# A change to a kernel

A Trainium2 kernel in raw Bass. Each change is traced through the code before it is run; then its result is given, and at the end why.

## The inputs

From the reference program:

~~~python
D_MODEL = 1024
BATCH = 1
SEQ = 256
DEPTH = 2
GRID_W = 64
CTX_LEN = 256
EPS = 1e-6
A_WIDTH = 512
A_CONV = 3
B_HEADS = 4
B_DK = 128
B_DV = 128
B_CONV = 3
B_CHUNK = 64
B_QK = B_HEADS * B_DK
B_VW = B_HEADS * B_DV
IN_EVEN = 3 * A_WIDTH + 2 * B_QK + 2 * B_VW + 4 * B_HEADS
MIX_EVEN = A_WIDTH + B_VW
C_HEADS = 8
C_Q_LORA = 384
C_KV_LORA = 256
C_NOPE = 128
C_ROPE = 64
C_VDIM = 128
C_QBLOCK = 128
IN_ODD = C_Q_LORA + C_KV_LORA + C_ROPE
MIX_ODD = C_HEADS * C_VDIM
ROPE_BASE = 10000.0
P_HEADS = 8
P_NKEYS = 128
P_NEXP = P_NKEYS * P_NKEYS
P_DKEY = 128
P_TOPK = 16
P_BLOCK = 128
N_EVEN = (DEPTH + 1) // 2
N_ODD = DEPTH // 2
kernel_name = 'hybrid_conv_deltanet_mla_peer_dit'
~~~

The reference program's inputs, by name, type and shape:

~~~text
x: float32 [1, 256, 1024]
c: float32 [1, 1024]
ctx: float32 [1, 256, 1024]
c_ctx: float32 [1024]
w_mod: float32 [2, 1024, 6144]
b_mod: float32 [2, 6144]
norm1: float32 [2, 1024]
norm2: float32 [2, 1024]
ev_w_in: float32 [1, 1024, 3600]
ev_a_conv: float32 [1, 3, 512]
ev_qkv_conv: float32 [1, 3, 1536]
ev_a_log: float32 [1, 2, 4]
ev_dt_bias: float32 [1, 2, 4]
ev_o_norm: float32 [1, 128]
ev_w_out: float32 [1, 1024, 1024]
od_w_in: float32 [1, 1024, 704]
od_q_norm: float32 [1, 384]
od_kv_norm: float32 [1, 256]
od_w_uq: float32 [1, 384, 1536]
od_w_ukv: float32 [1, 256, 2048]
od_w_out: float32 [1, 1024, 1024]
p_w_q: float32 [2, 1024, 1024]
p_keys: float32 [2, 8, 2, 128, 64]
p_u: float32 [2, 16384, 1024]
p_v: float32 [2, 16384, 1024]
norm_f: float32 [1024]
~~~

## The kernel

This version passes the check below. Parts that the changes do not touch are left out, as marked.

~~~python
from contextlib import ExitStack
import numpy as np
import concourse.bass as bass
from concourse import mybir
F32 = mybir.dt.float32
U32 = mybir.dt.uint32
ALU = mybir.AluOpType
ACT = mybir.ActivationFunctionType
AX = mybir.AxisListType.X
P = 128
D = 1024
KT = D // P
# ... lines 13 to 20 left out
PH = 8
# ... lines 22 to 39 left out
        self.sem = sem
# ... lines 41 to 46 left out
    def mark(self, ins, event):
        assert self.events[self.done] == event, (self.events[self.done], event)
        self.done += 1
        ins.then_inc(self.sem, 1)
class Steps:
    def __init__(self, eng, sem):
        self.eng, self.sem, self.n = eng, sem, 0
# ... lines 54 to 70 left out
def blank(n):
    for _ in range(n):
        yield
SECOND_CHUNK = 8
def both_chunks(chunk, s):
    def later(q):
        yield from blank(SECOND_CHUNK)
        yield from chunk(q)
# ... lines 79 to 89 left out
def beside(main, rest, part=lambda n: None):
    n = N_COLUMNS
    for i, _ in enumerate(y for y in main if y is not PART):
        for _ in range(2):
# ... lines 94 to 100 left out
def qkv_groups(s, g):
    if s:
        yield from blank(2)
# ... lines 104 to 116 left out
def rest_groups(s, g):
# ... lines 118 to 123 left out
        g.append(("bg", s, j))
        yield
    for t in (2 * s, 2 * s + 1):
# ... lines 127 to 132 stand in the diff
        yield
        for n in ("D", "KK", "QK"):
            g.extend((n, q, d) for d in range(2))
# ... lines 136 to 148 left out
    yield from both_chunks(chunk, s)
    if s == 0:
        g += [("ybT", 0), ("out0", 0, 0), ("out0", 0, 1), ("ybT", 1), ("out0", 1, 0)]
        g += [("ht", "p0", 0, h) for h in range(2)] + [("out0", 1, 1), ("q0a",)]
        g += [("ht", "p0", 1, h) for h in range(2)] + [("s0", 0, 0), ("q0b",), ("q0", 0, 2)]
# ... lines 154 to 160 stand in the diff
        g += [("s0", t, 3) for t in tiles]
    yield from blank(N_COLUMNS)
EARLY_TILES = (0, 1, 2)
# ... lines 164 to 167 left out
FIXED_BANK |= {("sc", HC + i): bank for i, bank in enumerate((0, 1, 2, 3, 1, 2, 2, 3))}
FIXED_BANK |= {("pT", HC + i): bank for i, bank in enumerate((0, 1, 0, 3, 3, 1, 2, 3))}
FIXED_BANK |= {("oT", p): bank for p, bank in enumerate((0, 0, 0, 1))}
FIXED_BANK |= {("s1", 2, 1, p): bank for p, bank in enumerate((1, 2))}
# ... lines 172 to 197 left out
def late_groups(g):
# ... lines 199 to 201 left out
    g += units("sc", 2) + units("pT", 1) + [("s1", 2, 1, p) for p in range(2)] + [("oT", 1)]
    g += units("pT", 2) + units("sc", 3) + [("oT", 2)] + units("pT", 3) + [("oT", 3)]
    g += [("out1", 3, 0), ("out1", 3, 1)] + pair(2, 2) + pair(2, 3)
# ... lines 205 to 210 stand in the diff
    first = [("ht", "m0", t, h) for t in (0, 1) for h in range(2)]
    for stages in (qkv_groups(0, first),):
        whole(stages)
    beside(mixer_groups(0, first), rest_groups(0, first))
    for names in WOVEN:
# ... lines 216 to 221 stand in the diff
    late_groups(second)
    return first + second
MODS = [(0, c) for c in (0, 2, 1, 3, *range(4, 12))] + [(1, c) for c in range(12)]
N_COLUMNS = 4
ROWS = 8
# ... lines 227 to 229 left out
    for _ in stages:
# ... lines 231 to 241 left out
def weight_loads():
    mods = [(("mod", i, c), ("mod", i, c)) for i, c in MODS]
    w_in = w_in_loads()
    loads = mods[:2] + w_in[:1] + mods[2:N_COLUMNS] + w_in[1:]
    places = list(FIRST_PLACES)
    loads += mods[N_COLUMNS:]
    loads += [(("w_out0", 0, c), ("out0", 1, c)) for c in range(2)]
# ... lines 249 to 251 left out
    loads += [(("w_out0", 1, c), ("out0", 3, c), c) for c in range(2)]
    loads += [(("w_q0", 1, c), ("q0", 1, 4 * c + 3), c) for c in range(2)]
    return loads
def build(nc, T, out):
    with ExitStack() as ctx:
        def sb(name, shape, dt=F32):
            return ctx.enter_context(nc.sbuf_tensor(name, shape, dt))
        def sem(name):
            return ctx.enter_context(nc.semaphore(name))
# ... lines 261 to 264 left out
        small = sb("small", [P, 1024])
# ... lines 266 to 289 left out
        mods = nc.dram_tensor("mods", (2, 2, 6, D), F32, kind="Internal").ap()
# ... lines 291 to 311 left out
        def mixer_memory(s):
# ... lines 313 to 332 left out
            if s == 0:
                m |= {"yb": area(15360, 4, 256), "kdK": area(12288, 2, 512), "R": [area(16384, 2, 512), area(5120, 2, 512)],
                      "tmp": [area(18432, 2, 512), area(6144, 2, 512)], "gate": area(19456, D),
                      "rows": area(8192, 2, 512), "modbc": area(0, 2, D), "hT": area(22528, KT, 256),
                      "qT": area(20480, PH, 256), "keys": area(12288, PH, 256), "osq": area(0, 2, 512)}
            else:
                w = lambda at, *shape: area(at, *shape, of=wring)
                m |= {"yb": area(20480, 4, 256), "kdK": w(10752, 2, 512), "R": [w(8192, 2, 512), w(5120, 2, 512)],
                      "tmp": [w(9216, 2, 512), w(6144, 2, 512)], "gate": w(8192, D),
                      "rows": w(9216, 2, 512), "modbc": w(10240, 2, D), "hT": w(8192, KT, 256),
# ... lines 343 to 351 left out
        peer_gate = area(10240, 2, D, of=wring)
# ... lines 353 to 391 left out
        peer_gate1 = area(5120, D, of=wring)
        gain_f = area(4096, D, of=wring)
        final = [area(21504, D), area(22528, D)]
        sT = small[:, 0:16]
        ab = small[:, 16:80].rearrange("p (t c) -> p t c", t=NTOK)
        ssq = small[:, 80:104]
        rstd = small[:, 104:128]
        alog = small[:, 128:136]
        dtb = small[:, 136:144]
        nexpa = small[:, 144:152]
        gdec = small[:, 152:184].rearrange("p (t c) -> p t c", t=NTOK)
        g1 = small[:, 184:216].rearrange("p (t c) -> p t c", t=NTOK)
        g2 = small[:, 216:248].rearrange("p (t c) -> p t c", t=NTOK)
# ... lines 405 to 410 stand in the diff
        def decay_to(d, t):
            at = 8 * d + 4 * (t % 2)
# ... lines 413 to 419 left out
        ossq = small[:, 376:392]
        orst = small[:, 392:408]
        lssq = small[:, 408:416]
        lrst = small[:, 416:424]
        smax = small[:, 424:440]
        nsmax = small[:, 440:456]
        ssum = small[:, 456:472]
        srec = small[:, 472:488]
        new_max, all_max, all_nmax, max_diff, alpha, new_sum, all_sum, all_rec, alpha_rec = (
            small[:, 840 + HC * i:840 + HC * i + HC] for i in range(9))
        sTin = small[:, 488:504]
        eps_col = small[:, 504:505]
        ogain = small[:, 512:640]
        GROUPS = group_names()
        N_FIRST = GROUPS.index(WOVEN[0][0])
        product = Order(sem("product_done"), GROUPS)
# ... lines 436 to 441 stand in the diff
        consts_landed = sem("consts_landed")
        ident_landed = sem("identity_landed")
# ... lines 444 to 449 left out
        bc_names = [("g0", 0), ("g0", 1), ("p0", 0), ("p0", 1), ("keys0", 0), ("keys0", 1),
                    ("m1",), ("lat",), ("g1",), ("p1",), ("keys1",), ("pg0",), ("pg1",), ("nf",)]
        bc_landed = {n: sem("landed_" + "_".join(map(str, n))) for n in bc_names}
        act_steps = sem("act_steps")
        dve_steps = sem("dve_steps")
        norm_events = ([(n, t) for s in range(2) for n in ("m0", "p0") for t in (2 * s, 2 * s + 1)]
# ... lines 456 to 492 left out
        x_ready = Order(sem("x_ready"), [("m0", t) for t in range(NTOK)] + [("p0", t) for t in range(NTOK)]
# ... lines 494 to 543 left out
        def out_bank(pe, name):
            bank, before = place_of[name]
            if before:
                pe.wait_ge(bank_free[bank], before)
            return ps[:, bank, :]
        def in_bank(eng, name):
            eng.wait_ge(product.sem, product.count(name))
            return ps[:, bank_of(name), :]
        def free_bank(ins, name):
            ins.then_inc(bank_free[bank_of(name)], 1)
        def taken(eng, name):
            bank, before = place_of[name]
            eng.wait_ge(bank_free[bank], before + 1)
# ... lines 557 to 572 left out
        def load_weight(sp, name, src):
# ... lines 574 to 578 left out
            sp.dma_start(weight_slot(slot), src).then_inc(w_landed[slot], 16)
# ... lines 580 to 582 left out
        def load_half(sp, i):
# ... lines 584 to 586 left out
            else:
                sp.wait_ge(product.sem, product.count((("out0", 1, 1), ("q0", 0, 3))[i // 2]))
            src = T["ev_w_in"][c][:, 2048 * half:2048 * half + 2048]
            sp.dma_start(half_slot(i), src).then_inc(half_landed[i % 4], 16)
# ... lines 591 to 634 left out
        def norm_act(act, stage, t, dst, first):
            e = ssq_ready.count((stage, t)) - 1
            act.wait_ge(*first)
# ... lines 638 to 640 left out
        def norm_act_halves(act, stage, t, dst, half, whole_x):
            e = ssq_ready.count((stage, t)) - 1
            first, eps = small[:, 960:961], small[:, 961:962]
# ... lines 644 to 650 left out
        def norm_dve(dve, step, stage, t, dst, gain, shift):
# ... lines 652 to 656 left out
            if shift is not None:
                step(last)
                last = nc.vector.tensor_tensor(dst, dst, shift, ALU.add)
            h_ready.mark(last, (stage, t))
        def norm_pe(pe, stage, t, src):
            pe.wait_ge(h_ready.sem, h_ready.count((stage, t)))
            for half in range(2):
                name = ("ht", stage, t, half)
                bank = out_bank(pe, name)
                for j in range(4):
                    c = 4 * half + j
                    last = nc.tensor.transpose(bank[:, j * P:(j + 1) * P], src[:, c * P:(c + 1) * P], const(IDENT))
                product.mark(last, name)
        def norm_take(eng, copy, stage, t, half, slot, dst=None):
            bank = in_bank(eng, ("ht", stage, t, half))
            free_bank(copy((hT if dst is None else dst)[:, 4 * half:4 * half + 4, tok(slot)], bank.rearrange("p (k t) -> p k t", k=4)),
                      ("ht", stage, t, half))
        def norm_scale_dve(dve, t, dst, stage="m0"):
# ... lines 675 to 677 left out
            h_ready.mark(nc.vector.tensor_scalar(dst, x[:, t, :], rstd[:, e:e + 1], None, ALU.mult), (stage, t))
# ... lines 679 to 710 left out
        def residual_half(dve, product_name, stage, t, c, gate, rows):
            cols = slice(512 * c, 512 * c + 512)
            bank = in_bank(dve, (product_name, t, c))
            free_bank(nc.vector.tensor_tensor(rows[:, c, :], bank, gate[:, cols], ALU.mult), (product_name, t, c))
# ... lines 715 to 719 left out
        def wait_stored(eng, n):
            for m in (n - 1, n):
                eng.wait_ge(rows_stored[m % 2], 32 * (m // 2 + 1))
        def mixer_dma(sp, s):
            m = MEM[s]
            last = 2 * s + 1
            if s == 1:
# ... lines 727 to 740 stand in the diff
                sp.wait_ge(h_ready.sem, h_ready.count(("p0", last)))
            else:
# ... lines 743 to 748 stand in the diff
            tiles = (2 * s, 2 * s + 1)
            def take_score(t, j):
                free_bank(copy(m["score"][:, t - 2 * s, 2 * j:2 * j + 2, :],
                               in_bank(act, ("s0", t, j)).rearrange("p (h n) -> p h n", h=2)), ("s0", t, j))
            def chunk(q):
# ... lines 754 to 763 left out
                yield from blank(3)
# ... lines 765 to 782 left out
                yield from blank(4)
# ... lines 784 to 789 left out
                yield from blank(2)
            yield from both_chunks(chunk, s)
            act.wait_ge(s_ready.sem, s_ready.count((2 * s + 1, 1)))
            act.wait_ge(product.sem, product.count(("dS", 2 * s + 1, 1)))
            for i, t in enumerate(tiles):
# ... lines 795 to 800 left out
            def take_yb(t):
                free_bank(copy(m["yb"][:, :, tok(t - tiles[0])], heads(in_bank(act, ("ybT", t)))), ("ybT", t))
            if s == 0:
                yield
                norm = lambda t: norm_act(act, "p0", t, m["hx2"][:, t, :], (x_ready.sem, x_ready.count(("m0", t))))
# ... lines 806 to 809 left out
                norm_take(act, copy, "p0", 0, 0, 0, m["hT"])
                norm(1)
                free_bank(copy(m["qT"][:, 0:2, tok(0)], two_heads(("q0a",))), ("q0a",))
                for half in range(2):
                    norm_take(act, copy, "p0", 1, half, 1, m["hT"])
# ... lines 815 to 819 left out
                        take_score(h % 2, (h - 2) // 2)
                yield
                return
# ... lines 823 to 830 stand in the diff
            yield
            for i, t in enumerate(tiles):
                norm_take(act, copy, "p0", t, 0, i, m["hT"])
                yield
            for _ in range(WEIGHT_STAGES):
                yield
            for h in range(PH):
                free_bank(copy(m["qT"][:, h, :], in_bank(act, ("q0", s, h))[:, 0:256]), ("q0", s, h))
                if h >= 2 and h % 2 == 0:
                    take_score(tiles[0], h // 2 - 1)
                yield
            take_score(tiles[0], 3)
            yield
        def mixer_dve(dve, s):
            V, step = nc.vector, dve_step
            m = MEM[s]
            tiles = (2 * s, 2 * s + 1)
# ... lines 848 to 858 left out
            def chunk(q):
# ... lines 860 to 880 left out
                for d in range(2):
                    taken(dve, ("KK", q, d))
                    b4 = beta[:, unit(q, d), 4 * d:4 * d + 4].unsqueeze(2).broadcast_to((P, HB, HALF))
# ... lines 884 to 985 left out
            yield from both_chunks(chunk, s)
            yield
            for i, t in enumerate(tiles):
# ... lines 989 to 1000 left out
            if s == 0:
                dve.wait_ge(bc_landed["g0", s], 16)
                dve.wait_ge(bc_landed["p0", s], 16)
                def residual(t, c):
                    residual_half(dve, "out0", "m0", t, c, m["gate"], m["rows"])
                def norm(t):
                    norm_dve(dve, step, "p0", t, m["hx2"][:, t, :], m["modbc"][:, 1, :], m["modbc"][:, 0, :])
# ... lines 1008 to 1011 left out
                norm_take(dve, V.tensor_copy, "p0", 0, 1, 0, m["hT"])
# ... lines 1013 to 1016 left out
                first_ranks_dve(RANKS[0:2])
                yield
# ... lines 1019 to 1031 stand in the diff
            yield
            yield
            for i, t in enumerate(tiles):
                norm_take(dve, V.tensor_copy, "p0", t, 1, i, m["hT"])
                yield
            for _ in range(WEIGHT_STAGES):
                yield
            for h in range(PH):
                if h >= 2 and h % 2:
                    take_score(tiles[1], h // 2 - 1)
                yield
            take_score(tiles[1], 3)
            yield
        def accumulate(dst, pairs, first=True, last=True):
# ... lines 1046 to 1051 stand in the diff
            tiles = (2 * s, 2 * s + 1)
            def by_head(name, lhsT, rhs, op=M):
                bank = out_bank(pe, name)
                for h in range(HB):
                    dst = bank[:, h * P:(h + 1) * P]
                    last = (M(dst, lhsT(h), rhs(h), start=True, stop=True) if op is M else TR(dst, lhsT(h), rhs(h)))
# ... lines 1058 to 1060 left out
            def by_block(name, lhsT, rhs, plus=None):
                bank = over_blocks(out_bank(pe, name))
                for u in range(2 * HB):
                    for i in range(2):
                        dst, c = bank[rows_of(i), u, :], rows_of(i)
                        last = M(dst, lhsT[c, u, :], rhs[c, u, :], start=True, stop=plus is None)
                        if plus is not None:
                            last = M(dst, block_ident_(i), plus[c, u, :], start=False, stop=True)
# ... lines 1069 to 1077 left out
            def scores(t, j):
                pe.wait_ge(bc_landed["keys0", s], 16)
# ... lines 1080 to 1087 left out
            def first_scores():
                w = [weights(pe, ("w_out0", s, c)).rearrange("p (k n) -> p k n", k=KT) for c in range(2)]
                pe.wait_ge(ya_ready, 2)
                def from_a(t, c):
                    accumulate(out_bank(pe, ("out0", t, c)), [(m["ya"][:, k, tok(t)], w[c][:, k, :]) for k in range(4)],
                               True, False)
                def from_b(t, c):
                    taken(pe, ("ybT", t))
                    product.mark(accumulate(ps[:, bank_of(("out0", t, c)), :],
                                            [(m["yb"][:, k, tok(t)], w[c][:, 4 + k, :]) for k in range(4)], False, True),
                                 ("out0", t, c))
                def turn_b(t):
                    pe.wait_ge(yb_ready.sem, yb_ready.count(t))
                    by_head(("ybT", t), lambda h: m["oacc"][:, t, h * P:(h + 1) * P], ident, TR)
                def first_queries(t, name):
                    wq = weights(pe, ("w_q0", s, 0)).rearrange("p (k n) -> p k n", k=KT)
                    for half in range(2):
                        taken(pe, ("ht", "p0", t, half))
# ... lines 1106 to 1215 left out
            yield from both_chunks(chunk, s)
# ... lines 1217 to 1220 left out
                yield
                return
            for i, t in enumerate(tiles):
# ... lines 1224 to 1230 stand in the diff
                taken(pe, ("ybT", t))
                for c in range(2):
                    w = weights(pe, ("w_out0", s, c)).rearrange("p (k n) -> p k n", k=KT)
                    bank = out_bank(pe, ("out0", t, c))
# ... lines 1235 to 1239 left out
                    product.mark(last, ("out0", t, c))
# ... lines 1241 to 1243 left out
            for i, t in enumerate(tiles):
                norm_pe(pe, "p0", t, m["hx2"][:, i, :])
                yield
            for _ in range(WEIGHT_STAGES):
                yield
            for t in tiles:
                for half in range(2):
                    taken(pe, ("ht", "p0", t, half))
            for h in range(PH):
# ... lines 1253 to 1258 left out
                if h >= 2:
                    scores(tiles[h % 2], h // 2 - 1)
                yield
            for t in tiles:
# ... lines 1263 to 1271 left out
        def woven_heads_pe(pe):
            m = MEM[0]
            for names in WOVEN:
                for name in names:
                    if name[0] == "q0":
                        first_query_of_head(pe, name[2])
                        continue
                    t, j = name[1:]
                    bank = out_bank(pe, name)
                    for k in range(2):
                        h = 2 * j + k
                        taken(pe, ("q0", 0, h))
                        last = nc.tensor.matmul(bank[:, 256 * k:256 * k + 256], m["qT"][:, h, tok(t)], m["keys"][:, h, :],
                                                start=True, stop=True)
                    product.mark(last, name)
                yield
        def woven_heads_act(act):
            copy, m = nc.scalar.copy, MEM[0]
            for names in WOVEN:
                for name in names:
                    if name[0] == "q0":
                        free_bank(copy(m["qT"][:, name[2], :], in_bank(act, name)[:, 0:256]), name)
                        continue
                    t, j = name[1:]
                    free_bank(copy(m["score"][:, t, 2 * j:2 * j + 2, :],
                                   in_bank(act, name).rearrange("p (h n) -> p h n", h=2)), name)
                yield
# ... lines 1299 to 1331 left out
        def qkv_pe(pe, s):
            M = nc.tensor.matmul
            h = MEM[s]["hT0"]
            tiles = (2 * s, 2 * s + 1)
# ... lines 1336 to 1389 left out
        def qkv_act(act, s):
# ... lines 1391 to 1395 left out
            if s:
                act.wait_ge(product.sem, product.count(("q0", 0, 7)))
                for i, t in enumerate((2, 3)):
# ... lines 1399 to 1448 left out
        def qkv_dve(dve, s):
# ... lines 1450 to 1456 left out
            if s:
                yield
                for i, t in enumerate((2, 3)):
# ... lines 1460 to 1462 left out
                for t in (2, 3):
                    modulated_dve(dve, s, t)
# ... lines 1465 to 1470 stand in the diff
                                        op0=ALU.mult, op1=ALU.min))
            dve.sem_inc(sp_dve, 1)
# ... lines 1473 to 1497 left out
            step(V.scalar_tensor_tensor(out=gdec[:, at, :], in0=g1[:, at, :], scalar=-1.0,
                                        in1=nexpa.unsqueeze(1).broadcast_to(across), op0=ALU.mult, op1=ALU.mult))
# ... lines 1500 to 1508 left out
        def rest_pe(pe, s):
            h = MEM[s]["hT0"]
            for b in range(4):
                bank = out_bank(pe, ("ga", s, b))
                for i in range(2):
                    w = w_in_block(pe, s, 1 + i, b)
                    last = accumulate(bank[:, 256 * i:256 * i + 256], [(w[:, k, :], h[:, k, :]) for k in range(KT)])
                    if i == 0:
                        yield
                product.mark(last, ("ga", s, b))
                yield
            for j in range(2):
                bank = out_bank(pe, ("bg", s, j))
                for i in range(2):
                    w = w_in_block(pe, s, 0, 2 * j + i)
                    last = accumulate(bank[:, 256 * i:256 * i + 256], [(w[:, k, :], h[:, k, :]) for k in range(KT)])
                    if i == 0:
                        yield
                product.mark(last, ("bg", s, j))
                yield
            for i in range(2):
                t = 2 * s + i
                bank = out_bank(pe, ("z", t))
                for half in range(2):
                    if s == 0:
                        w = weights(pe, ("w_in", 6))[:, 2048 * half:2048 * half + 2048]
                    else:
                        w = half_weights(pe, 6, half)
                    w = w.rearrange("p (k n) -> p k n", k=4)
                    last = accumulate(bank, [(h[:, 4 * half + k, tok(i)], w[:, k, :]) for k in range(4)],
                                      half == 0, half == 1)
                    if half == 0:
                        yield
                product.mark(last, ("z", t))
                yield
        def rest_act(act, s):
            A_, copy = nc.scalar.activation, nc.scalar.copy
            m = MEM[s]
            def scaled(b):
                taken(act, ("ga", s, b))
                xa_conv.mark(A_(m["ya"][:, b, :], m["u"][:, b % 2, :], ACT.Copy, scale=conv_w[:, b, 1:2]), (s, b))
            for b in range(4):
                yield
                if b >= 2:
                    taken(act, ("ga", s, b - 2))
                gate_taken.mark(copy(m["cg"][:, b % 2, :], in_bank(act, ("ga", s, b))[:, 0:256]), (s, b))
                if b >= 1:
                    scaled(b - 1)
                yield
            yield
            scaled(3)
            yield
            yield from blank(2)
            for t in (2 * s, 2 * s + 1):
                yield
                free_bank(A_(m["z"][:, t % 2, :], in_bank(act, ("z", t)), ACT.Silu), ("z", t))
                yield
# ... lines 1566 to 1629 left out
        def mod_dve(dve, n):
# ... lines 1631 to 1633 left out
            row = mod_row[n % ROWS]
            V.tensor_tensor(row, ps[:, 6 + n % 2, 0:P], row, ALU.add).then_inc(mod_taken, 1)
# ... lines 1636 to 1657 left out
        def first_block(block):
            @block.sync
            def _(sp):
# ... lines 1661 to 1670 left out
                sp.dma_start(small[:, 672:800], T["w_ab"]).then_inc(w_ab_landed, 16)
# ... lines 1672 to 1689 left out
            def _(pool):
# ... lines 1691 to 1699 left out
                pool.dma_start(alog, T["a_log"].partition_broadcast(P)).then_inc(consts_landed, 16)
                pool.dma_start(dtb, T["dt_bias"].partition_broadcast(P)).then_inc(consts_landed, 16)
                pool.dma_start(ogain, T["o_norm"].partition_broadcast(P)).then_inc(consts_landed, 16)
# ... lines 1703 to 1748 left out
            def _(pe):
# ... lines 1750 to 1760 left out
                first = first_half_pe(pe)
# ... lines 1762 to 1810 left out
        for n, (gk, slot) in enumerate(RING_SLOT.items()):
# ... lines 1812 to 1846 left out
        def head_act(act, G, par, rank_next, between=lambda: None):
            act.wait_ge(ranked, G + 1)
            for j in range(len(groups_of(G))):
                if j in STAGE_AT:
                    between()
# ... lines 1852 to 1872 left out
            dve.wait_ge(peer_straight, T_ + 1)
        def last_gate(T_):
# ... lines 1875 to 1881 stand in the diff
                else:
                    dve.wait_ge(product.sem, product.count(("q1", 3, 3)))
# ... lines 1884 to 1926 left out
        def head_pe(pe, G, between=lambda: None):
            for j, ks in enumerate(groups_of(G)):
                if j in STAGE_AT:
                    between()
# ... lines 1931 to 1950 left out
        def rank_dve(G, par):
# ... lines 1952 to 1981 left out
            step(V.tensor_tensor(onehot[:, :, :, :], iota16[:, :].unsqueeze(1).unsqueeze(1).broadcast_to(across),
                                 pos_ab[:, :, :].unsqueeze(3).broadcast_to(across), ALU.is_equal))
            yield
            step(V.tensor_tensor(onehot[:, :, :, :], onehot[:, :, :, :],
                                 top_idx[:, :, :].unsqueeze(2).broadcast_to(across), ALU.mult))
# ... lines 1987 to 2004 left out
        def rank_steps(rank, first, last):
            for _ in range(first, last):
                next(rank)
        def head_dve(dve, G, place, rank_next, rank_after, between=lambda starts: None, sum_before=lambda: None):
            for k in range(TOPK):
# ... lines 2010 to 2017 left out
                if k % GRP == GRP - 1:
                    between(k // GRP in STAGE_AT)
                else:
                    between(False)
# ... lines 2022 to 2031 left out
        def heads_dve(dve, heads, between=lambda starts: None, at_head=lambda G: None):
            first, last = heads[0] // PH, heads[-1] // PH
            ranks = {G: RANKS[G] for G in heads}
            for G in heads:
                T_ = G // PH
                at_head(G)
                head_dve(dve, G, tile_place(T_), ranks.get(G + 1), ranks.get(G + 2), between,
                         (lambda: tile_sum_dve(dve, T_ - 1, tile_place(T_ - 1))) if T_ > first and G % PH == 0
# ... lines 2040 to 2043 left out
        def tile_place(T_):
            return hx2[:, T_, :] if T_ < NTOK else hx2_1[T_ - 2]
        def first_ranks_dve(ranks):
# ... lines 2047 to 2058 stand in the diff
        def weave(stages):
            return lambda: next(stages, None)
        def behind(*parts):
            yield
            for stages in parts:
                yield from stages
        def in_turn(*parts):
            for stages in parts:
                yield from stages
        def by_part(stages):
# ... lines 2069 to 2071 left out
            def between(starts):
# ... lines 2073 to 2078 left out
            return between
        EARLY_AT = (2 * PH + 1, 3 * PH + 1)
        def weave_at(G):
            return sum(G >= first for first in EARLY_AT)
        def load_late(sp, name, dst, src):
            sp.dma_start(dst, src).then_inc(late_landed[name], 16)
# ... lines 2085 to 2125 left out
        def rope(dve, dst, src, t, nh, tmp, last_read=None):
# ... lines 2127 to 2193 left out
        def early_pe(pe, tiles):
            sums_copied(pe, max(tiles))
            for t in tiles:
                if t == 0:
                    pe.wait_ge(bc_landed["m1",], 32)
# ... lines 2199 to 2218 left out
        def early_act(act, tiles):
            copy = nc.scalar.copy
            for t in tiles:
                if t == 0:
                    free_bank(copy(small[:, 800:832], in_bank(act, ("mcol",))[:, 0:32]), ("mcol",))
                norm_act(act, "m1", t, xn[t], (x_ready.sem, x_ready.count(("p0", max(t, 1)))))
# ... lines 2225 to 2243 left out
        def early_dve(dve, tiles):
            dve.wait_ge(bc_landed["lat",], 48)
# ... lines 2246 to 2347 left out
        def part_act(act):
            copy = nc.scalar.copy
            yield from blank(BLANK_QUERIES + 1)
# ... lines 2351 to 2371 left out
        def part_dve(dve, head_now):
            V = nc.vector
            yield from blank(BLANK_QUERIES)
            rope_queries(dve, 2)
            yield from blank(4)
# ... lines 2377 to 2391 left out
        def sums_and_mixer(block):
            table = T["experts0"]
            @block.sync
            def _(sp):
# ... lines 2396 to 2402 left out
                sp.dma_start(lat_gain[:, 0:QL], T["q_norm"].partition_broadcast(P)).then_inc(bc_landed["lat",], 16)
                sp.dma_start(lat_gain[:, QL:QL + KVL], T["kv_norm"].partition_broadcast(P)).then_inc(bc_landed["lat",], 16)
                sp.dma_start(rope_cs, T["rope"]).then_inc(bc_landed["lat",], 16)
                wait_stored(sp, len(MODS) - 1)
                for s in range(2):
                    sp.dma_start(mod_rows1[16 * s:16 * s + 16], mods[1, s, 0:2].rearrange("v (k p) -> (v k) p", p=P)).then_inc(
                        bc_landed["m1",], 16)
# ... lines 2410 to 2414 left out
            @block.gpsimd
            def _(pool):
# ... lines 2417 to 2423 stand in the diff
                    if G % PH == PH - 1:
# ... lines 2425 to 2431 stand in the diff
            @block.vector
            def _(dve):
                head = [0]
                weaves = [by_part(behind(woven_heads_dve(dve), qkv_dve(dve, 1), rest_dve(dve, 1), mixer_dve(dve, 1))),
                          by_part(behind(early_dve(dve, (0, 1)))), by_part(behind(early_dve(dve, (2,)), part_dve(dve, lambda: head[0])))]
# ... lines 2437 to 2446 left out
        def unit_scores_pe(pe, p):
# ... lines 2448 to 2450 left out
            for i, u in enumerate(pair_of(p)):
# ... lines 2452 to 2477 left out
        def unit_outputs_pe(pe, p):
            bank = out_bank(pe, ("oT", p))
            for i, u in enumerate(pair_of(p)):
# ... lines 2481 to 2488 left out
        def second_block(block):
            @block.sync
            def _(sp):
# ... lines 2492 to 2499 left out
                sp.dma_start(keys1, T["keys1"]).then_inc(bc_landed["keys1",], 16)
# ... lines 2501 to 2506 left out
            def _(pool):
                pool.wait_ge(x_ready.sem, x_ready.count(("p0", 3)))
                pool.dma_start(shift_p1, mods[1, 1, 3].partition_broadcast(P)).then_inc(bc_landed["p1",], 16)
                pool.dma_start(scale_p1, mods[1, 1, 4].partition_broadcast(P)).then_inc(bc_landed["p1",], 16)
                pool.wait_ge(product.sem, product.count(("qrT", 2)))
                pool.dma_start(gate1, mods[1, 1, 2].partition_broadcast(P)).then_inc(bc_landed["g1",], 16)
            @block.scalar
            def _(act):
# ... lines 2515 to 2518 left out
                norm_act_halves(act, "m1", 3, xn[3], 1, (x_ready.sem, x_ready.count(("p0", 3))))
# ... lines 2520 to 2557 left out
            def _(dve):
# ... lines 2559 to 2591 left out
                dve.wait_ge(bc_landed["g1",], 16)
                for c in range(2):
                    residual_half(dve, "out1", "m1", 2, c, gate1, rows1[2])
                dve.wait_ge(bc_landed["p1",], 32)
# ... lines 2596 to 2705 left out
        def s1_pe(pe, t, j):
            pe.wait_ge(bc_landed["keys1",], 16)
# ... lines 2708 to 2724 left out
        def late_pe(pe):
# ... lines 2726 to 2759 left out
            yield from blank(2)
# ... lines 2761 to 2767 left out
            yield
            for j in range(4):
                q1_pe(pe, 3, j)
# ... lines 2771 to 2776 stand in the diff
            yield
            yield
            for u in pair_of(2):
# ... lines 2780 to 2794 left out
            yield from blank(7)
# ... lines 2796 to 2804 left out
            yield
            for j in range(4):
                q1_take(act, copy, 3, j)
# ... lines 2808 to 2813 stand in the diff
            yield PART
            unit_scale_dve(dve, HC + 3)
            yield
# ... lines 2817 to 2843 left out
            yield from blank(2)
# ... lines 2845 to 2849 left out
            yield from blank(3)
# ... lines 2851 to 2858 left out
            yield from blank(2)
# ... lines 2860 to 2863 left out
        def last_sums(block):
            tiles, G0 = (2, 3), 4 * PH
# ... lines 2866 to 2870 left out
            def _(act):
                between = weave(behind(late_act(act)))
                for G in range(G0, 6 * PH):
                    head_act(act, G, G % 2, G < 6 * PH - 1, between)
# ... lines 2875 to 2878 left out
                nc.scalar.activation(small[:, 505:506], eps_col, ACT.Sqrt)
                norm_act_halves(act, "f", 3, final[1], 2, (x_ready.sem, x_ready.count(("p1", 3))))
            @block.tensor
            def _(pe):
                between = weave(late_pe(pe))
                for G in range(G0, 6 * PH):
                    head_pe(pe, G, between)
            @block.vector
            def _(dve):
                def at_head(G):
# ... lines 2889 to 2895 stand in the diff
                dve.wait_ge(ssq_ready.sem, e + 1)
                dve_step(nc.vector.reciprocal(rstd[:, e:e + 1], rstd[:, e:e + 1]))
                for c in range(2):
                    cols = slice(512 * c, 512 * c + 512)
                    scaled = nc.vector.scalar_tensor_tensor(out=final[1][:, cols], in0=x[:, 3, cols], scalar=rstd[:, e:e + 1],
                                                            in1=gain_f[:, cols], op0=ALU.mult, op1=ALU.mult)
# ... lines 2902 to 2905 left out
            @block.sync
            def _(sp):
# ... lines 2908 to 2915 stand in the diff
                    if c:
                        sp.wait_ge(h_ready.sem, h_ready.count(("f", 3)))
# ... lines 2918 to 2941 left out
def kernel(**inputs):
    import concourse.bacc as bacc
    from concourse.bass_utils import run_bass_kernel_spmd
# ... lines 2945 to 2961 left out
    arrays = {
# ... lines 2963 to 2977 left out
        "norm_f": a["norm_f"], "consts": consts, "iota16": iota, "rope": rope,
    }
    nc = bacc.Bacc("TRN2", target_bir_lowering=False, num_devices=1, dynamic_dma_scratch_size=8192)
    feed, T = {}, {}
    for name, v in arrays.items():
        feed[f"in_{name}"] = np.ascontiguousarray(v)
        T[name] = nc.dram_tensor(f"in_{name}", v.shape, F32, kind="ExternalInput").ap()
# ... lines 2985 to 2988 left out
~~~

## The check

Each version is built for the chip and then run in the instruction-level simulator with its race detector on. The run must end, and the outputs must be finite and agree with the reference within bounds. A version can fail by a data race, a semaphore race, a deadlock, NaN or inf, wrong values, a read of memory that it has not written, or a refusal by the build. The simulator fills memory that was never written with NaN and refuses most reads of bytes that still belong to an earlier tile.

## Change 1, to the kernel above

~~~diff
--- before.py
+++ after.py
@@ -127,6 +127,8 @@
         yield
         g.append(("z", t))
         yield
+def spread_names(row, i):
+    return [("spread", row, i, c) for c in range(2)]
 def mixer_groups(s, g):
     tiles = (2 * s, 2 * s + 1)
     def chunk(q):
@@ -154,7 +156,9 @@
         for h in range(3, WOVEN_FROM):
             g += [("q0", 0, h), ("s0", h % 2, (h - 2) // 2)]
     else:
-        g += [("ybT", t) for t in tiles] + [("out0", t, c) for t in tiles for c in range(2)]
+        g += [("ybT", t) for t in tiles]
+        g += spread_names("g0", 0) + spread_names("p0", 0) + spread_names("p0", 1)
+        g += [("out0", t, c) for t in tiles for c in range(2)]
         g += [("ht", "p0", t, h) for t in tiles for h in range(2)]
         for h in range(PH):
             g += [("q0", s, h)] + ([("s0", tiles[h % 2], h // 2 - 1)] if h >= 2 else [])
@@ -205,6 +209,7 @@
     g += [("ht", "p1", 3, h) for h in range(2)]
     for j in range(4):
         g += pair(3, j)
+    g += spread_names("pg1", 0) + spread_names("nf", 0)
 WOVEN_FROM = 6
 WOVEN = [[("q0", 0, 6)], [("q0", 0, 7), ("s0", 0, 2)], [("s0", 1, 2), ("s0", 0, 3)], [("s0", 1, 3)]]
 def group_names():
@@ -216,6 +221,8 @@
         first += names
     for stages in (qkv_groups(1, first), rest_groups(1, first), mixer_groups(1, first)):
         whole(stages)
+    for i in range(2):
+        first += spread_names("pg0", i)
     second = []
     early_groups(second)
     attention_groups(second)
@@ -405,6 +412,7 @@
         beta = small[:, 248:280].rearrange("p (t c) -> p t c", t=NTOK)
         mod_columns = small[:, 640:672].rearrange("p (v k s) -> p v k s", v=2, k=KT)
         w_ab = small[:, 672:800].rearrange("p (k n) -> p k n", k=KT)
+        ones_row = small[0:1, 672:800]
         mod_columns1 = small[:, 800:832].rearrange("p (s v k) -> p s v k", s=2, v=2)
         def expo(s):
             return small[:, 280 + 48 * s:328 + 48 * s]
@@ -436,6 +444,7 @@
         bank_free = [sem(f"bank_free{b}") for b in range(NBANK)]
         w_landed = [sem(f"w_landed{i}") for i in range(4)]
         w_ab_landed = sem("w_ab_landed")
+        ones_ready = sem("ones_row_ready")
         first_w_landed = sem("first_w_in_half_landed")
         half_landed = [sem(f"half_landed{i}") for i in range(4)]
         x_landed = sem("x_landed")
@@ -727,14 +736,17 @@
                 sp.wait_ge(product.sem, product.count(("dS", 3, 1)))
                 sp.wait_ge(s_ready.sem, s_ready.count((3, 1)))
                 sp.wait_ge(osq_ready.sem, osq_ready.count(3))
+            if s == 1:
+                sp.dma_start(m["gate"][0:1, :], mods[0, s, 2:3]).then_inc(bc_landed["g0", s], 16)
+                sp.dma_start(m["modbc"][0:1], mods[0, s, 3:5].unsqueeze(0)).then_inc(bc_landed["p0", s], 16)
             for c in range(2):
                 load_weight(sp, ("w_out0", s, c), T["ev_w_out"][c])
-            wait_stored(sp, 5)
-            sp.dma_start(m["gate"], mods[0, s, 2].partition_broadcast(P)).then_inc(bc_landed["g0", s], 16)
             if s == 0:
+                wait_stored(sp, 5)
+                sp.dma_start(m["gate"], mods[0, s, 2].partition_broadcast(P)).then_inc(bc_landed["g0", s], 16)
                 sp.wait_ge(osq_ready.sem, osq_ready.count(1))
-            wait_stored(sp, 9)
-            sp.dma_start(m["modbc"], mods[0, s, 3:5].partition_broadcast(P)).then_inc(bc_landed["p0", s], 16)
+                wait_stored(sp, 9)
+                sp.dma_start(m["modbc"], mods[0, s, 3:5].partition_broadcast(P)).then_inc(bc_landed["p0", s], 16)
             for c in range(2):
                 load_weight(sp, ("w_q0", s, c), T["w_q0"][c])
             if s == 1:
@@ -743,6 +755,7 @@
                 sp.wait_ge(osq_ready.sem, osq_ready.count(1))
             sp.dma_start(m["keys"], T["keys"][0]).then_inc(bc_landed["keys0", s], 16)
         WEIGHT_STAGES = 5
+        ROW_STAGES = 5
         def mixer_act(act, s):
             A_, copy = nc.scalar.activation, nc.scalar.copy
             m = MEM[s]
@@ -823,8 +836,13 @@
             for t in tiles:
                 take_yb(t)
             yield
-            for _ in range(WEIGHT_STAGES + 8):
-                yield
+            yield from blank(WEIGHT_STAGES - 3)
+            spread_act(act, "g0", 0, m["gate"])
+            yield
+            for i in range(2):
+                spread_act(act, "p0", i, m["modbc"][:, i, :])
+                yield
+            yield from blank(8)
             for i, t in enumerate(tiles):
                 norm_act(act, "p0", t, m["hx2"][:, i, :], (x_ready.sem, x_ready.count(("m0", tiles[1]))))
             yield
@@ -1019,13 +1037,14 @@
                 return
             for _ in range(WEIGHT_STAGES):
                 yield
-            dve.wait_ge(bc_landed["g0", s], 16)
+            spread(dve, "g0", 0)
             for t in tiles:
                 for c in range(2):
                     yield
                     residual_half(dve, "out0", "m0", t, c, m["gate"], m["rows"])
                     yield
-            dve.wait_ge(bc_landed["p0", s], 16)
+            for i in range(2):
+                spread(dve, "p0", i)
             for i, t in enumerate(tiles):
                 norm_dve(dve, step, "p0", t, m["hx2"][:, i, :], m["modbc"][:, 1, :], m["modbc"][:, 0, :])
                 yield PART
@@ -1046,6 +1065,18 @@
             for i, (l, r) in enumerate(pairs):
                 ins = nc.tensor.matmul(dst, l, r, start=first and i == 0, stop=last and i == len(pairs) - 1)
             return ins
+        def spread_pe(pe, row, i, landed, src):
+            pe.wait_ge(ones_ready, 1)
+            pe.wait_ge(landed, 16)
+            for c, name in enumerate(spread_names(row, i)):
+                bank = out_bank(pe, name)
+                product.mark(nc.tensor.matmul(bank, ones_row, src[0:1, 512 * c:512 * c + 512], start=True, stop=True), name)
+        def spread_act(act, row, i, dst):
+            for c, name in enumerate(spread_names(row, i)):
+                free_bank(nc.scalar.copy(dst[:, 512 * c:512 * c + 512], in_bank(act, name)), name)
+        def spread(eng, row, i):
+            for name in spread_names(row, i):
+                taken(eng, name)
         def mixer_pe(pe, s):
             M, TR = nc.tensor.matmul, nc.tensor.transpose
             m = MEM[s]
@@ -1224,7 +1255,11 @@
                 pe.wait_ge(yb_ready.sem, yb_ready.count(t))
                 by_head(("ybT", t), lambda h: m["oacc"][:, i, h * P:(h + 1) * P], ident, TR)
             yield
-            for _ in range(WEIGHT_STAGES):
+            yield from blank(WEIGHT_STAGES - 3)
+            spread_pe(pe, "g0", 0, bc_landed["g0", s], m["gate"])
+            yield
+            for i in range(2):
+                spread_pe(pe, "p0", i, bc_landed["p0", s], m["modbc"][:, i, :])
                 yield
             pe.wait_ge(ya_ready, 2 * s + 2)
             for i, t in enumerate(tiles):
@@ -1465,6 +1500,8 @@
                     yield PART
                 yield
             free_bank(V.tensor_copy(small[:, 16 + 32 * s:48 + 32 * s], in_bank(dve, ("ab", s))[:, 0:32]), ("ab", s))
+            if s:
+                V.memset(ones_row, 1.0).then_inc(ones_ready, 1)
             taken(dve, ("ab", s))
             step(V.tensor_tensor(g1[:, at, :], ab[:, at, 0:8], dtb.unsqueeze(1).broadcast_to(across), ALU.add))
             step(V.scalar_tensor_tensor(out=g2[:, at, :], in0=g1[:, at, :], scalar=-1.0, in1=g1[:, at, :],
@@ -1875,7 +1912,7 @@
             return peer_gate1 if T_ == 5 else peer_gate[:, 1, :]
         def crossed_scaled_dve(dve, T_, i):
             if i == 0:
-                dve.wait_ge(bc_landed[f"pg{T_ // 5}",], 16 if T_ == 5 else 32)
+                spread(dve, f"pg{T_ // 5}", 0 if T_ == 5 else 1)
                 dve.wait_ge(slot_free, (T_ + 1) * SLOTS - TOPK + SINGLES_FROM + RING)
                 if T_ == 3:
                     dve.wait_ge(product.sem, product.count(("o", HC // 2 - 1)))
@@ -2047,12 +2084,22 @@
             rank_steps(ranks[0], 0, RANK_STEPS)
             rank_steps(ranks[1], 0, RANK_EARLY)
         def peer_gate_dma(sp):
-            for s in range(2):
-                sp.dma_start(peer_gate[:, s, :], mods[0, s, 5].partition_broadcast(P)).then_inc(bc_landed["pg0",], 16)
+            sp.dma_start(peer_gate[0:1], mods[0, :, 5].unsqueeze(0)).then_inc(bc_landed["pg0",], 16)
+        def peer_gates_pe(pe):
+            yield from blank(ROW_STAGES)
+            for i in range(2):
+                spread_pe(pe, "pg0", i, bc_landed["pg0",], peer_gate[:, i, :])
+                yield
+        def peer_gates_act(act):
+            yield from blank(ROW_STAGES)
+            for i in range(2):
+                spread_act(act, "pg0", i, peer_gate[:, i, :])
+                yield
         def peer_residual_dve(dve, layer, t):
             place = tile_place(t + 2 * layer)
             gate = peer_gate1 if layer else peer_gate[:, t // 2, :]
-            dve.wait_ge(bc_landed[f"pg{layer}",], 16 if layer else 32)
+            for i in range(1 if layer else 2):
+                spread(dve, f"pg{layer}", i)
             gated.mark(nc.vector.tensor_tensor(place, place, gate, ALU.mult), (layer, t))
             dve.wait_ge(gated.sem, gated.count((layer, t)))
             x_ready.mark(nc.vector.tensor_tensor(x[:, t, :], x[:, t, :], place, ALU.add), (f"p{layer}", t))
@@ -2417,7 +2464,8 @@
                 sums_of_heads_pool(pool, range(4 * PH), table)
             @block.scalar
             def _(act):
-                between = [weave(behind(woven_heads_act(act), qkv_act(act, 1), rest_act(act, 1), mixer_act(act, 1))),
+                between = [weave(behind(woven_heads_act(act), qkv_act(act, 1), rest_act(act, 1), mixer_act(act, 1),
+                                        peer_gates_act(act))),
                            weave(behind(early_act(act, (0, 1)))), weave(behind(early_act(act, (2,)), part_act(act)))]
                 for G in range(4 * PH):
                     head_act(act, G, G % 2, G < 4 * PH - 1, between[weave_at(G)])
@@ -2425,7 +2473,8 @@
                         tile_sum_act(act, G // PH, tile_place(G // PH))
             @block.tensor
             def _(pe):
-                between = [weave(in_turn(woven_heads_pe(pe), qkv_pe(pe, 1), rest_pe(pe, 1), mixer_pe(pe, 1))),
+                between = [weave(in_turn(woven_heads_pe(pe), qkv_pe(pe, 1), rest_pe(pe, 1), mixer_pe(pe, 1),
+                                         peer_gates_pe(pe))),
                            weave(early_pe(pe, (0, 1))), weave(in_turn(early_pe(pe, (2,)), part_pe(pe)))]
                 for G in range(4 * PH):
                     head_pe(pe, G, between[weave_at(G)])
@@ -2771,6 +2820,10 @@
                 yield
                 s1_pe(pe, 3, j)
                 yield
+            spread_pe(pe, "pg1", 0, bc_landed["pg1",], peer_gate1)
+            yield
+            spread_pe(pe, "nf", 0, bc_landed["nf",], gain_f)
+            yield
         def late_act(act):
             copy = nc.scalar.copy
             unit_exp_act(act, HC + 3)
@@ -2808,6 +2861,10 @@
                 yield
                 s1_take(act, copy, 3, j)
                 yield
+            spread_act(act, "pg1", 0, peer_gate1)
+            yield
+            spread_act(act, "nf", 0, gain_f)
+            yield
         def late_dve(dve):
             unit_outputs_dve(dve, 0)
             unit_scale_dve(dve, HC + 2)
@@ -2889,7 +2946,7 @@
                     if G == 6 * PH - 2:
                         peer_residual_dve(dve, 1, 2)
                     if G == 6 * PH - 1:
-                        dve.wait_ge(bc_landed["nf",], 16)
+                        spread(dve, "nf", 0)
                         norm_dve(dve, dve_step, "f", 2, final[0], gain_f, None)
                 heads_dve(dve, range(G0, 6 * PH), by_part(behind(late_dve(dve))), at_head)
                 e = ssq_ready.count(("f", 3)) - 1
@@ -2908,8 +2965,8 @@
                 sp.wait_ge(product.sem, product.count(("out1", 3, 0)))
                 load_late(sp, "q1_2", w_q1[2], T["w_q1_2"])
                 sp.wait_ge(product.sem, product.count(("out1", 3, 1)))
-                sp.dma_start(peer_gate1, mods[1, 1, 5].partition_broadcast(P)).then_inc(bc_landed["pg1",], 16)
-                sp.dma_start(gain_f, T["norm_f"].partition_broadcast(P)).then_inc(bc_landed["nf",], 16)
+                sp.dma_start(peer_gate1[0:1, :], mods[1, 1, 5:6]).then_inc(bc_landed["pg1",], 16)
+                sp.dma_start(gain_f[0:1, :], T["norm_f"].unsqueeze(0)).then_inc(bc_landed["nf",], 16)
                 sp.wait_ge(h_ready.sem, h_ready.count(("f", 2)))
                 sp.dma_start(out[tok(0), :], final[0]).then_inc(stored, 16)
                 for c in range(2):
~~~

### Trace

1. The diff, in order.
- `spread_names(row, i)` gives two names. The product order gains six names in `mixer_groups(1)`, four `pg0` names at the end of `first`, and four `pg1`/`nf` names at the end of `late_groups`.
- `ones_row` aliases `w_ab` at `small[0:1, 672:800]`; semaphore `ones_ready` is new.
- `mixer_dma(sp, 1)` loads one row of `gate` and one of each `modbc` half, before `w_out0`. Its `wait_stored(5)` and `wait_stored(9)` go.
- `mixer_act`, `mixer_dve`, `mixer_pe` gain spreads in the s=1 tail.
- `spread_pe`, `spread_act`, `spread` are new; the DVE memsets `ones_row` in `qkv_dve` for s=1.
- `pg0` gets one DMA and generators `peer_gates_pe` and `peer_gates_act`.
- `late_pe` and `late_act` gain `pg1` and `nf`; the DVE waits and sync DMAs follow.

2. Shapes. `mods[0, s, 2:3]` is (1,1024), against `gate[0:1, :]` (1,1024). `mods[0, s, 3:5].unsqueeze(0)` is (1,2,1024), against `modbc[0:1]`. `mods[0, :, 5].unsqueeze(0)` is (1,2,1024), against `peer_gate[0:1]`. `mods[1, 1, 5:6]` is (1,1024). `T["norm_f"].unsqueeze(0)` is (1,1024) if the array is flat, which the old `partition_broadcast(P)` use fits; its array line gives no shape. No mismatch shows.

3. The matmul. Stationary `ones_row` is [1,128], moving is [1,512], both from partition 0, and the output is [128,512] fp32. That is 2048 bytes per partition, one bank exactly. Each has `start=True, stop=True`, so it overwrites. out[p,n] = 1.0 * row[n]: the broadcast. ScalarE may read PSUM and write SBUF. All legal.

4. Is `w_ab` dead when the memset runs? The preceding DVE copy uses `in_bank(dve, ("ab", s))`, which waits for the s=1 product. By the Trainium skill's TensorE matmul page, matmuls complete in program order, so earlier ab matmuls have finished reading too. The memset carries `ones_ready` itself, and `spread_pe` waits for 1. Columns 672:800 meet neither `mod_columns` (640:672) nor `mod_columns1` (800:832), nor the nine softmax areas from 840. Some users of `small` are not printed, so a later reuse cannot be ruled out there; no printed line makes one.

5. Removed DRAM waits: is row v=2 or v=3,4 of `mods[0,1]` stored? Row v takes c=2v and 2v+1, so 4,5 and 6..9. In `MODS`, positions 4..11 are c=4..11. The s=0 branch on the same sync engine keeps `wait_stored(sp, 5)` and `wait_stored(sp, 9)`. Each waits for rows n-1 and n with 32 per row, the same storage that formerly served both s. The sync stream runs `mixer_dma` for s=0 first, since its rows feed the first block. Parity semaphores at 32*(9//2+1)=160 and 160 cover rows 0..9. The removed waits were redundant.

6. Moved destination writes. `gate` is wring 8192..9216, over `R`; `modbc` is 10240..12288, over `kdK` at 10752..11776. Before the DMAs, sync waits `dS (3,1)`, `s_ready (3,1)` and `osq_ready 3`. These cover the last PE reads and the last state work. The DMAs formerly followed the weight slot waits as well. Are those needed for wring? Earlier PE weight reads precede `dS (3,1)` in PE order. The slot map and some tail accesses are unprinted; nothing printed leaves a user open.

7. In-place spread. ACT copies into `dst[:, 512*c...]` including row 0, the matmul source. Copy c waits through `in_bank` for product c, so matmul c has read its source. Matmul 1 reads 512..1023 while copy 0 writes 0..511: disjoint. For `modbc`, i=0 and i=1 are different 1024-column halves. The chain DMA -> PE wait 16 -> product -> ACT -> `bank_free` -> DVE `taken` is complete.

8. Semaphore counts. `g0,1` and `p0,1` get one DMA each, 16. `pg0` formerly took two DMAs, 32; now one, 16, and `spread_pe` waits for 16. No printed wait for 32 on `pg0` survives: `crossed_scaled_dve` and `peer_residual_dve` both changed. `pg1` and `nf` stay 16. `taken` waits `before + 1`, and PE's next use of that bank waits for the previous release, so increments by ACT and DVE on it are ordered.

9. Order and stages in mixer 1. The names run ybT, g0, p0 0, p0 1, out0. PE: `blank(2)`, g0 + yield, two p0 + yields = 5 stages, equal to `WEIGHT_STAGES`. ACT: 2+1+2+8 = 13, as before (5+8). DVE yields 5, then waits g0. PE has issued all six matmuls before out0, and ACT copies them in the same order with no wait on DVE. Is there a cycle? DVE's wait for g0 needs only PE, sync and ACT work already issued, and sync's `osq_ready 3` precedes it. None found.

10. pg0. `behind`/`in_turn` place `peer_gates_*` after the mixer, and `first` lists the four names there, i=0 then i=1. `peer_gate` shares 10240..12288 with `modbc`; the wait on its DMA is unprinted but its position is unchanged. PE now blocks on that DMA instead of DVE alone. Could the generator run out of `between` calls before G=17? 5+2 = 7 extra stages are needed. `STAGE_AT` and the head at which `peer_residual_dve(dve, 0, t)` stands are left out. An unfinished generator would trip `mark`, and a DVE wait ahead of the PE stage could hang. This stays a risk with no failing line.

11. `crossed_scaled_dve` waits only i=1 for pg0 with `peer_gate[:, 1, :]`, the gate it reads. `peer_residual_dve` waits both i. For T_=5 it waits pg1.

12. Late part. PE and ACT append pg1 then nf after the last `s1_pe`/`s1_take`, matching `late_groups`. Scores of tile 3 are needed by heads from 40, so the two added stages come well before the waits at G=46 and 47. Sync issues both rows after `out1 (3,1)`, before its wait on `f 2`, so it cannot wait for what it feeds.

13. Bank rotation: 6+4 new names shift some of the following unfixed banks. The placement code is unprinted, but `place_of` supplies both bank and count, so producers and releases agree. Consumption of the new names is in issue order; a clash with the fixed banks of the late attention could only cost a hang, and no printed line shows one.

14. Weighing: no fault follows from the printed lines. The riskiest access is the early row DMA over `R` and `kdK`, closed by the `dS`, `s_ready` and `osq_ready` waits above it. The leftover doubt is stage count or bank order ending in a hang. The forecast is a pass.

Verdict before the run: it passes the check (chance of passing: 70 in 100).

### Result

The version passed the check.

## Why change 1 passed

A near version failed with a semaphore race:

~~~text
SemaphoreRace: PE (I-10514) waits for semaphore $140 landed_p0_1 >= 16, which can be met by SP (I-3559) (incremented it to 16) and also by SP (I-3560) (incremented it to 32): on hardware the wait may pass after either.
~~~

From that version to this one:

~~~diff
--- before.py
+++ after.py
@@ -739,6 +739,5 @@
             if s == 1:
                 sp.dma_start(m["gate"][0:1, :], mods[0, s, 2:3]).then_inc(bc_landed["g0", s], 16)
-                for i in range(2):
-                    sp.dma_start(m["modbc"][0:1, i, :], mods[0, s, 3 + i:4 + i]).then_inc(bc_landed["p0", s], 16)
+                sp.dma_start(m["modbc"][0:1], mods[0, s, 3:5].unsqueeze(0)).then_inc(bc_landed["p0", s], 16)
             for c in range(2):
                 load_weight(sp, ("w_out0", s, c), T["ev_w_out"][c])
@@ -1069,5 +1068,5 @@
         def spread_pe(pe, row, i, landed, src):
             pe.wait_ge(ones_ready, 1)
-            pe.wait_ge(landed, 16 * (i + 1))
+            pe.wait_ge(landed, 16)
             for c, name in enumerate(spread_names(row, i)):
                 bank = out_bank(pe, name)
@@ -2086,6 +2085,5 @@
             rank_steps(ranks[1], 0, RANK_EARLY)
         def peer_gate_dma(sp):
-            for s in range(2):
-                sp.dma_start(peer_gate[0:1, s, :], mods[0, s, 5:6]).then_inc(bc_landed["pg0",], 16)
+            sp.dma_start(peer_gate[0:1], mods[0, :, 5].unsqueeze(0)).then_inc(bc_landed["pg0",], 16)
         def peer_gates_pe(pe):
             yield from blank(ROW_STAGES)
~~~

Two rows must reach `modbc`, and `spread_pe` waits before each one. It could most easily have broken on how many DMAs feed the semaphore behind those waits.

Here one DMA brings both rows: `sp.dma_start(m["modbc"][0:1], mods[0, s, 3:5].unsqueeze(0))`, with 16 on `bc_landed["p0", s]`. `pe.wait_ge(landed, 16)` is therefore met only by that whole transfer, for i=0 and i=1 alike. `peer_gate_dma` does the same for `pg0`.

The near version issued one DMA per row on the same semaphore and waited for `16 * (i + 1)`. Its message names the wait `landed_p0_1 >= 16`, the i=0 wait, which SP I-3559 or SP I-3560 can meet. These are likely the two row DMAs. The message shows the race: either increment can meet the wait, as the second is ordered neither after the wait nor after the first.

The Trainium skill's DMA page gives the chip's reason. SDMA engines finish independently, so with two DMAs in flight on one semaphore, the second one's early increments can fill the first one's count. The near version's `pg0` pair had the same form, but the message does not report it.

After landing, each copy waits for the product of its own half, so no copy overwrites row 0 before the matmul has read it.

The trace in hindsight. The forecast was right. Step 8 decided it: one DMA each for `g0` and `p0` of s=1 and for `pg0`, with a wait for 16. It checked that the totals agree but did not say why two DMAs in flight on one semaphore would be unsafe with a wait at 16. Step 7 closed the in-place copy. Steps 4, 6, 10 and 13 rested partly on left-out lines: later users of `small`, the other users of the weight ring, the stage count before G=17 and the bank placement. Step 5 placed the s=0 call of `mixer_dma` first by inference. The pass settles these doubts for the simulator run only; the chip was not run.

To carry over. When broadcasts are replaced by row loads that several waits guard, count the DMAs on each landing semaphore: a wait at 16 is sound where a single DMA feeds it, not where a second DMA on it is ordered neither after the wait nor after the first.
